# A change to a kernel

A Trainium2 kernel in raw Bass. Each change is traced through the code before it is run; then its result is given, and at the end why.

## The inputs

From the reference program:

~~~python
D_MODEL = 2048
BATCH = 1
SEQ = 512
DEPTH = 1
HEAD_DIM = 64
ATTN_GROUPS = ((128, 1), (512, 4), (2048, 16))
N_ATTN_GROUPS = len(ATTN_GROUPS)
ATTN_HEADS_PER_GROUP = 8
ATTN_HEADS = N_ATTN_GROUPS * ATTN_HEADS_PER_GROUP
ATTN_WIDTH = ATTN_HEADS * HEAD_DIM
ATTN_OUT_WIDTH = ATTN_HEADS_PER_GROUP * HEAD_DIM
ALIBI_MAX_BIAS = 8.0
RWKV_HEADS = 16
RWKV_WIDTH = RWKV_HEADS * HEAD_DIM
DECAY_LORA = 64
ICLR_LORA = 64
GATE_LORA = 160
N_DIRS = 2
N_BRANCHES = 2
RWKV_IN_WIDTH = 3 * RWKV_WIDTH + DECAY_LORA + ICLR_LORA + GATE_LORA
IN_WIDTH = 3 * ATTN_WIDTH + RWKV_IN_WIDTH + N_BRANCHES * D_MODEL
FFN_HIDDEN = -(-8 * D_MODEL // (3 * 256)) * 256
RMS_EPS = 1e-6
GN_EPS = 64e-5
L2_EPS = 1e-12
NEG_INF = -1e30
kernel_name = 'hybrid_dilated_attn_rwkv7_swiglu'
_drawn_inputs = setup_inputs
def setup_inputs(seed: int = 0) -> dict:
    key = jax.random.key(seed)
    ks = jax.random.split(key, 26)
    f32 = jnp.float32
    def nrm(k, shape, scale):
        return jax.random.normal(k, shape, f32) * scale
    L, C = DEPTH, RWKV_WIDTH
    ramp = jnp.linspace(-6.0, -1.0, C, dtype=f32)
    return {
        'x': nrm(ks[0], (BATCH, SEQ, D_MODEL), 1.0),
        'norm1_w': 1.0 + nrm(ks[1], (L, D_MODEL), 0.05),
        'w_in': nrm(ks[2], (L, D_MODEL, IN_WIDTH), D_MODEL ** -0.5),
        'b_gate': nrm(ks[3], (L, N_BRANCHES, D_MODEL), 0.1),
        'q_norm_w': 1.0 + nrm(ks[4], (L, HEAD_DIM), 0.05),
        'k_norm_w': 1.0 + nrm(ks[5], (L, HEAD_DIM), 0.05),
        'shift_mu_prev': jax.random.uniform(ks[6], (L, RWKV_IN_WIDTH), f32, 0.0, 0.5),
        'shift_mu_next': jax.random.uniform(ks[7], (L, RWKV_IN_WIDTH), f32, 0.0, 0.5),
        'decay_w0': ramp + nrm(ks[8], (L, N_DIRS, C), 0.1),
        'decay_w2': nrm(ks[9], (L, N_DIRS, DECAY_LORA, C), 0.5 * DECAY_LORA ** -0.5),
        'iclr_a0': nrm(ks[10], (L, N_DIRS, C), 0.1),
        'iclr_a2': nrm(ks[11], (L, N_DIRS, ICLR_LORA, C), 0.5 * ICLR_LORA ** -0.5),
        'gate_g2': nrm(ks[12], (L, GATE_LORA, C), GATE_LORA ** -0.5),
        'k_k': 0.85 + nrm(ks[13], (L, C), 0.05),
        'k_a': 1.0 + nrm(ks[14], (L, C), 0.05),
        'r_k': nrm(ks[15], (L, RWKV_HEADS, HEAD_DIM), 0.1),
        'ln_x_w': 1.0 + nrm(ks[16], (L, C), 0.05),
        'ln_x_b': nrm(ks[17], (L, C), 0.02),
        'w_branch_attn': nrm(ks[18], (L, ATTN_OUT_WIDTH, D_MODEL), ATTN_OUT_WIDTH ** -0.5),
        'w_branch_rwkv': nrm(ks[19], (L, C, D_MODEL), C ** -0.5),
        'w_out': nrm(ks[20], (L, D_MODEL, D_MODEL), D_MODEL ** -0.5),
        'norm2_w': 1.0 + nrm(ks[21], (L, D_MODEL), 0.05),
        'w_ffn_gate': nrm(ks[22], (L, D_MODEL, FFN_HIDDEN), D_MODEL ** -0.5),
        'w_ffn_up': nrm(ks[23], (L, D_MODEL, FFN_HIDDEN), D_MODEL ** -0.5),
        'w_ffn_down': nrm(ks[24], (L, FFN_HIDDEN, D_MODEL), FFN_HIDDEN ** -0.5),
    }
def setup_inputs(seed=0):
    import zlib
    import numpy as np
    out = dict(_drawn_inputs(seed))
    spreads = {}
    factors = {'b_gate': 4.112,
     'q_norm_w': 8.0,
     'k_norm_w': 8.0,
     'decay_w2': 4.689,
     'iclr_a0': 4.052,
     'k_k': 4.098,
     'k_a': 2.991,
     'ln_x_w': 3.573,
     'ln_x_b': 8.0}
    for name, (base, spread) in spreads.items():
        noise = np.random.default_rng([zlib.crc32(name.encode()), seed]).standard_normal(out[name].shape)
        drawn = base * np.exp(spread * noise) if base else spread * noise
        out[name] = __import__('jax').numpy.asarray(drawn.astype(out[name].dtype))
    for name, factor in factors.items():
        out[name] = (out[name] * factor).astype(out[name].dtype)
    return out
~~~

## The kernel

This version passes the check below. Parts that the changes do not touch are left out, as marked.

~~~python
from contextlib import ExitStack
import numpy as np
import concourse.bass as bass
from concourse import mybir
F32 = mybir.dt.float32
F32R = mybir.dt.float32r
ALU = mybir.AluOpType
ACT = mybir.ActivationFunctionType
AX = mybir.AxisListType
P = 128
SEQ, D_MODEL = 512, 2048
TT = SEQ // P
KD = D_MODEL // P
# ... lines 14 to 22 left out
FFN = 5632
KF = FFN // P
# ... lines 25 to 38 left out
CH = 64
NCH = SEQ // CH
NQ = 4
HALF = 32
PARAMS = {}
# ... lines 44 to 51 left out
N_PARAM_A = PARAMS["w0"][0]
# ... lines 53 to 56 left out
def two_faced(nc, ctx, name, shape):
    with nc.sbuf_tensor(name + "_rounded", shape, F32R) as rounded:
        pass
    return rounded, ctx.enter_context(nc.sbuf_tensor(name + "_plain", shape, F32))
# ... lines 61 to 70 left out
class Step:
    def __init__(self, c, it=0, per=0, outer=0, outer_per=0, loads=0):
        self.c, self.it, self.per, self.outer, self.outer_per = c, it, per, outer, outer_per
        self.slot, self.loads = c % 2, loads
    def count(self, back=0):
# ... lines 76 to 79 left out
def load_slab(sp, g, n, parts):
    if n.c >= 2:
        sp.wait_ge(g.w_lo_ready, n.count(2))
    at = 0
# ... lines 84 to 98 left out
def products(pe, g, n, ks, bank, hi, lo, start=True, stop=True):
# ... lines 100 to 106 left out
def param(g, name, i=0, n=1):
    at = PARAMS[name][0] + i
    return g.params[:, at:at + n]
def scan_masks(pool, g, made_masks):
    c = [0]
    def count(ins):
# ... lines 113 to 118 left out
    count(pool.affine_select(out=sv, in_=sv, compare_op=ALU.not_equal, fill=0.0, base=0,
                             pattern=[[0, NQ], [1, CH]], channel_multiplier=0))
    count(pool.tensor_tensor(g.eyes[:, :], g.ident[:, 0:CH], g.ident[:, CH:2 * CH], ALU.add))
    for j, op in enumerate((ALU.is_gt, ALU.is_ge)):
        count(pool.affine_select(out=g.order[:, j, :], in_=g.order[:, j, :], compare_op=op, fill=0.0, base=CH,
                                 pattern=[[1, CH]], channel_multiplier=-1))
    pool.wait_ge(made_masks, c[0])
    for j, op in enumerate((ALU.is_gt, ALU.is_ge)):
        count(pool.affine_select(out=g.order[0:CH, j, :], in_=g.order[0:CH, j, :], compare_op=op, fill=0.0, base=0,
                                 pattern=[[1, CH]], channel_multiplier=-1))
# ... lines 129 to 167 left out
KH = KD // 2
# ... lines 169 to 214 left out
        for name, which in stages:
# ... lines 216 to 221 left out
def phase_scan(nc, g, a, zt, yt, nb, yb):
    w_in = a["w_in"].rearrange("l (k p) n -> (l p) k n", p=P)
    with ExitStack() as ctx:
        sb = lambda n, s, d=F32: ctx.enter_context(nc.sbuf_tensor(n, s, d))
        sem = nc.alloc_semaphore
# ... lines 227 to 229 left out
        with ExitStack() as early:
            early.enter_context(nc.sbuf_tensor("before_y", [P, 9 * CH], F32))
            y_early = g.y_early = early.enter_context(nc.sbuf_tensor("y_early", [P, 2 * NQ, SEQ], F32))
# ... lines 233 to 246 left out
        low = [sb(f"low{s}", [P, NQ, P]) for s in S2]
# ... lines 248 to 265 left out
        def place(n):
# ... lines 267 to 286 left out
        with nc.Block() as block:
            @block.gpsimd
            def _(pool):
# ... lines 290 to 312 left out
            def _(sp):
                def load(n):
                    s, h, at = place(n)
# ... lines 316 to 333 left out
                for slot in SLOTS:
# ... lines 335 to 337 left out
                    if 0 <= v < NUNIT:
# ... lines 339 to 341 left out
                        if s == 1:
# ... lines 343 to 345 left out
                            for z in S2:
                                src = nb[it % 4, z].rearrange("q (e i) t -> (q e) i t", e=2)
                                for hb in range(2):
                                    at = 8 * (2 * hb + z)
# ... lines 350 to 360 left out
                    if slot % 2 and 0 <= slot + 1 < NUNIT:
# ... lines 362 to 365 left out
                        for s in S2:
# ... lines 367 to 371 left out
                            for hb in range(2):
                                src = yb[it % 2, 8 * (2 * hb + s):8 * (2 * hb + s) + 8, :].rearrange("(q e) (i t) -> e i q t", e=2, t=HALF)
                                for e in range(2):
                                    at = CH * e + HALF * hb
                                    sp.dma_start(d_bd[s][at:at + HALF, :, at:at + HALF], src[e]).then_inc(d_landed[s], 16)
                            for e in range(2):
                                at = CH * e
# ... lines 379 to 386 left out
                    if 0 <= u < NUNIT:
                        s, h, at = place(u)
# ... lines 389 to 404 left out
            def _(act):
# ... lines 406 to 411 left out
                def high(h):
                    if h >= PRE_RAW:
                        act.wait_ge(w_landed[place_of(h, RING)], 16 * ((h - PRE_RAW) // RING + 1))
                    if h >= RING - 1:
                        act.wait_ge(w_used, h - RING + 2)
                    act.copy(hi_half(h), raw_half(w_raw, h)).then_inc(hi_ready, 1)
# ... lines 418 to 489 left out
            def _(dve):
# ... lines 491 to 603 left out
            def _(pe):
# ... lines 605 to 706 left out
                for slot in SLOTS:
                    at, b = tiles_before(slot), bonus_in(slot)
                    c, left = slab_end(slot)
                    for name, which in PE_SLOT:
# ... lines 711 to 716 left out
                        if name in GATE_SHARE:
                            for at in range(at, tiles_after(slot, name)):
                                gate_tile(at, bonuses)
                            at = tiles_after(slot, name)
# ... lines 721 to 734 left out
ATT_PER_PAIR = 6
# ... lines 736 to 742 left out
NLOUT = 4
# ... lines 744 to 759 left out
    p, which = divmod(x - Q0, 3)
# ... lines 761 to 849 left out
def phase_project(nc, g, a, zt, oat):
    w_in = a["w_in"].rearrange("l (k p) n -> (l p) k n", p=P)
    NP = ATTN_HPG // 2
    H = ATTN_HPG
    NH = 2 * N_SLOT
    with ExitStack() as ctx:
        sb = lambda n, s, d=F32: ctx.enter_context(nc.sbuf_tensor(n, s, d))
        ps = lambda n, s: ctx.enter_context(nc.psum_tensor(n, s, F32))
        sem = nc.alloc_semaphore
# ... lines 859 to 914 left out
        def rows(name, src, n):
            at = PARAMS[name][0]
            t, at = (rows_a, at) if at < N_PARAM_A else (rows_b, at - N_PARAM_A)
# ... lines 918 to 921 left out
        for nm, key in (("mu_prev", "shift_mu_prev"), ("mu_next", "shift_mu_next")):
            rows(nm, a[key][:, 0:26 * P].rearrange("l (k p) -> (l k) p", p=P), 26)
            at = PARAMS[nm][0] + 26
            row_loads.append((rows_a[at:at + 1, 0:32], a[key][:, 26 * P:26 * P + 32]))
        for nm, key in (("qn", "q_norm_w"), ("kn", "k_norm_w")):
            at = PARAMS[nm][0]
# ... lines 928 to 947 left out
        with nc.Block() as block:
            @block.sync
            def _(sp):
                def weights(h):
# ... lines 952 to 955 left out
                    col, k = slab_rows(h // 2)[0], (h % 2) * KH
# ... lines 957 to 973 left out
                for t in range(TT):
                    sp.dma_start(x_tok[:, t, :], a["x"][0, t * P:(t + 1) * P, :]).then_inc(x_landed[t], 16)
                    if t == 0:
                        sp.wait_ge(zeroed, 2)
                        dst, src = row_loads[0]
# ... lines 979 to 983 left out
                for s in range(N_SLOT + 2):
# ... lines 985 to 998 left out
                    j, at = divmod(s - A0, ATT_PER_PAIR)
# ... lines 1000 to 1046 left out
            def _(pool):
# ... lines 1048 to 1070 left out
            def _(act):
                def high(h):
                    if h < NH + PRE_HI:
                        act.wait_ge(w_landed[h % RING], 16 * (h // RING + 1))
                        if h >= RING - 1:
                            act.wait_ge(w_used, h - RING + 2)
                        act.copy(hi_half(h), raw_half(w_raw, h)).then_inc(hi_ready, 1)
# ... lines 1078 to 1097 left out
                for s in range(N_SLOT):
                    for name, n in pro_act(s):
# ... lines 1100 to 1107 left out
                        elif name == "take_v0":
                            act.wait_ge(made, PE_DONE["turn_v0", n])
                            act.copy(v_tok[0][:, :, :], pt_ps[:, 0:7, :]).then_inc(taken_act, 1)
                        elif name == "take_v12":
                            act.wait_ge(made, PE_DONE["turn_v12", n])
                            act.copy(v_tok[1][:, :, :], pt_ps[:, 0:4, :])
                            act.copy(v_tok[2][:, :, :], pt_ps[:, 4:8, :]).then_inc(taken_act, 1)
# ... lines 1115 to 1119 left out
                        elif name == "take_p":
                            act.wait_ge(made, PE_DONE["turn_p", n])
                            nb = 8 if att_unit(n)[1] == 0 else 4
                            act.copy(p_t[:, 0:nb, :], pt_ps[:, 0:nb, :]).then_inc(taken_act, 1)
# ... lines 1124 to 1167 left out
                        elif name == "job":
                            kind, z, p = LORA_JOBS[n]
                            src, dst = two_banks(sc_ps)[n % 2], lout[:, n % NLOUT, :]
# ... lines 1171 to 1173 left out
                            if kind == "g":
                                act.copy(dst, src).then_inc(taken_act, 1)
                            else:
                                act.activation(dst, src, ACT.Sigmoid, bias=param(g, "w0" if kind == "w" else "a0", z * 8 + p)).then_inc(taken_act, 1)
# ... lines 1178 to 1181 left out
            def _(dve):
# ... lines 1183 to 1196 left out
                def scale(t):
                    at = 0 if t < TT - 1 else D_MODEL // 2
                    dve.wait_ge(rstd_ready, t + 1)
                    dve.tensor_scalar(x_tok[:, t, at:D_MODEL], x_tok[:, t, at:D_MODEL], rstd[:, t:t + 1], None, ALU.mult).then_inc(scaled_dve, 1)
                def low_h(k):
                    dve.wait_ge(high_ready, k + 1)
                    dve.scalar_tensor_tensor(out=g.h_lo[:, k, :], in0=turn_banks[k % 2][:, :], scalar=param(g, "norm1", k),
                                             in1=g.h_hi[:, k, :].bitcast(F32), op0=ALU.mult, op1=ALU.subtract).then_inc(low_ready, 1)
# ... lines 1205 to 1226 left out
                for s in range(N_SLOT + 1):
                    for name, n in pro_dve(s):
                        if name in ("shift", "take"):
                            dve.wait_ge(w_used, 2 * n + 2)
                            src, rows = bank[n % 2], P
# ... lines 1232 to 1240 left out
                            if name == "take":
                                dve.tensor_copy(o[:, :], src[:, :]).then_inc(taken_dve, 1)
# ... lines 1243 to 1324 left out
                        elif name == "less_top":
# ... lines 1326 to 1329 left out
                            dve.tensor_tensor(m_row[n], m_row[n], m_top, ALU.subtract).then_inc(taken_dve, 1)
# ... lines 1331 to 1352 left out
            def _(pe):
# ... lines 1354 to 1396 left out
                for s in range(1, N_SLOT):
                    k = 0
                    for name, n, tiles in pro_pe(s):
# ... lines 1400 to 1406 left out
                        elif name == "job":
                            kind, z, p = LORA_JOBS[n]
                            o, c = two_banks(sc_ps)[n % 2], slice(p * P, (p + 1) * P)
                            pe.wait_ge(taken_dve, DVE_DONE["low", 4 if kind == "g" else 2])
# ... lines 1411 to 1488 left out
BT = 4
NBLK = KF // BT
NPART = KF
RSLOT = 4
MULTS = ("a12b21", "a11b11", "s1t1", "s2t2", "s3t3", "s4b22", "a22t4")
SUMS = ("t1", "t2", "t3", "t4")
FIRST_PART = 4
CHAIN_BEFORE = {"a12b21": None, "a11b11": None, "s1t1": "a12b21", "s2t2": "a11b11", "s3t3": "s2t2", "s4b22": "s1t1", "a22t4": "s3t3"}
FRESH = ("a12b21", "a11b11", "s1t1")
IN_Y = ("a12b21", "s1t1", "s4b22")
LEFT_OF = {"a11b11": 0, "a22t4": 1, "a12b21": 2, "s1t1": 3, "s2t2": 4, "s3t3": 5, "s4b22": 6}
GOES_TO = {"a12b21": (0, 0), "a11b11": (0, 0), "s1t1": (1, 1), "s2t2": (0, 1), "s3t3": (1, 1), "s4b22": (0, 1), "a22t4": (1, 0)}
def part_of(q):
    return q // 2, MULTS[:FIRST_PART] if q % 2 == 0 else MULTS[FIRST_PART:]
def parts_before(t):
    q = max(t - BT, 0)
    return len(MULTS) * (q // 2) + FIRST_PART * (q % 2)
def slab_unit(t, u):
    return 4 * t + parts_before(t) + u
def mult_unit(n, x):
    j = MULTS.index(x)
    q = 2 * n + (j >= FIRST_PART)
# ... lines 1511 to 1523 stand in the diff
    w_b = a["w_branch_rwkv"].rearrange("l (k p) n -> (l p) k n", p=P)
    w_o = a["w_out"].rearrange("l (k p) n -> (l p) k n", p=P)
    w_g = a["w_ffn_gate"].rearrange("l (k p) n -> (l p) k n", p=P)
    w_u = a["w_ffn_up"].rearrange("l (k p) n -> (l p) k n", p=P)
    w_d = a["w_ffn_down"].rearrange("l (k p) n -> (l p) k n", p=P)
    KA, KB = ATTN_HPG * HEAD_DIM // P, RW // P
    SB, SO = KD, 2 * KD
    HT = SEQ // 2
    NCHUNK = 2 * NBLK
    with ExitStack() as ctx:
        sem = nc.alloc_semaphore
        bank = [ctx.enter_context(nc.psum_tensor(f"f_bank{i}", [P, SEQ], F32)) for i in range(8)]
        hid, plain = two_faced(nc, ctx, "hid", [P, 22, SEQ])
        def lefts(v):
            return v.rearrange("p a n -> p (a n)").rearrange("p (q i n) -> p q i n", q=2, i=len(MULTS))
        hid_plain, sum_plain = plain[:, 14:18, :], plain[:, 18:20, :].rearrange("p a n -> p (a n)")
# ... lines 1540 to 1543 left out
        NP = NPAIR
        sums, y_back, bonus, gate = (g.act_plain[:, k * NP:(k + 1) * NP, :] for k in range(4))
        def wkv(p, n=1):
            t, at = (g.y_early, p) if p < NQ else (sums, p - NQ)
            return t[:, at:at + n, :] if n > 1 else t[:, at, :]
        def backward(p):
            return g.y_early[:, NQ + p, :] if p < NQ else y_back[:, p, :]
        gate_b = g.act_plain[:, KD:2 * KD, :]
# ... lines 1552 to 1564 left out
        act_hi, act_lo = g.act_hi, g.act_lo
        (merged_ready, mhi_ready, mlo_ready, part_ready, gated, mix_used, x2_ready, sq_ready, made_x2, s_ready, root, chain,
         h2hi_ready, h2lo_ready, diag_ready, spread, scaled, upped, sig_ready, gs_ready, hid_ready, turned) = (sem("f_" + n) for n in (
             "merged_ready", "mhi_ready", "mlo_ready", "part_ready", "gated", "mix_used", "x2_ready", "sq_ready", "made_x2",
# ... lines 1569 to 1579 stand in the diff
        xin_landed = [sem(f"f_xin_landed{i}") for i in range(NX)]
        out_stored = sem("f_out_stored")
        (w_ready, mean_made, d_ready, gsq_ready, var_made, gs_done, groot, gchain, gy_ready, bc_made, gn_chain, go_ready, ohi_ready,
# ... lines 1583 to 1591 left out
            return Step(SO + q, loads=FEWER)
        def unit_of(v, i):
            return v[i // 2][:, KH * (i % 2):KH * (i % 2) + KH, :]
# ... lines 1595 to 1600 stand in the diff
        def high(r):
            return unit_of(g.w_hi, r % RSLOT)
        def low(r):
            return unit_of(g.w_lo, r % RSLOT)
        def wait_slot(e, r):
            if r >= RSLOT:
# ... lines 1607 to 1613 stand in the diff
            return v[:, p, i:i + n, :].rearrange("p i n -> p (i n)")
        def by_tokens(c, t):
            return x2[:, 4 * c:4 * c + 4, t * P:(t + 1) * P]
# ... lines 1617 to 1628 left out
        with nc.Block() as block:
            @block.sync
            def _(sp):
# ... lines 1632 to 1678 left out
                for q in range(KD):
                    n = outp(q)
                    c, i = divmod(q, 4)
                    sp.wait_ge(g.w_lo_ready, n.count(2))
# ... lines 1683 to 1690 left out
                def slab_load(t, u):
# ... lines 1692 to 1694 left out
                    else:
                        sp.wait_ge(g.w_lo_ready, outp(KD - 2).count())
                    w, k = (w_g, w_u)[u // 2], KH * (u % 2)
# ... lines 1698 to 1719 stand in the diff
                    if t + 1 < KF:
                        slab_load(t + 1, 0)
                        slab_load(t + 1, 1)
                    n, odd = divmod(t - BT + 1, 2)
                    if not odd and 0 <= n < NCHUNK:
                        for x in ("w21", "w11", "w12", "w22"):
                            right_load(n, x)
                    if t + 1 < KF:
                        slab_load(t + 1, 2)
                        slab_load(t + 1, 3)
                for c in range(2):
                    for x in ("a11b11", "s3t3", "s4b22", "a22t4"):
                        for i in range(2):
                            half, right = GOES_TO[x]
                            t, cols = 2 * (1 - half) + i, 2 * right + c
                            sp.wait_ge(x2_ready, KD + 2 * mult_count(NCHUNK - 2 + c, x) + i - 1)
# ... lines 1736 to 1739 left out
            def _(pe):
                def branch_slab(m):
# ... lines 1742 to 1746 left out
                    hi, lo = (g.oa_hi, g.oa_lo) if m < SB else (g.or_hi, g.or_lo)
                    wh, wl, n = branch_tiles(g.w_hi, m), branch_tiles(g.w_lo, m), branch_place(m)[3]
                    for k in range(n):
                        pe.matmul(bank[m % 4][:, :], wl[:, k, :], hi[:, k, :], start=k == 0, stop=False)
                        pe.matmul(bank[m % 4][:, :], wh[:, k, :], lo[:, k, :], start=False, stop=False)
# ... lines 1752 to 1790 left out
                for q in range(KD):
                    st = outp(q)
                    c, i = divmod(q, 4)
                    pe.wait_ge(g.w_lo_ready, st.count())
# ... lines 1795 to 1818 left out
                def slab_step(t, u, k, stop):
                    r = slab_unit(t, u)
                    o, wh, wl, kk = bank[6 + u // 2][:, :], high(r), low(r), KH * (u % 2) + k
                    pe.matmul(o, wl[:, k, :], act_hi[:, kk, :], start=kk == 0, stop=False)
                    pe.matmul(o, wh[:, k, :], act_lo[:, kk, :], start=False, stop=False)
                    return pe.matmul(o, wh[:, k, :], act_hi[:, kk, :], start=False, stop=stop)
# ... lines 1825 to 1830 left out
                def slab(t, u):
                    slab_ready(t, u)
                    for k in range(KH):
                        ins = slab_step(t, u, k, u % 2 == 1 and k == KH - 1)
                    ins.then_inc(unit_used, 1)
                def mult_bank(x, i):
                    return bank[(4 if x in IN_Y else 0) + i][:, :]
                def mult(n, x):
                    r = mult_unit(n, x)
# ... lines 1840 to 1847 stand in the diff
                            pe.wait_ge(x2_ready, KD + 2 * mult_count(n, before) + i - 1)
                        elif n:
                            pe.wait_ge(x2_ready, KD + 2 * mult_count(n - 1, "s4b22" if x in IN_Y else "a22t4") + i - 1)
                        o = mult_bank(x, i)
                        for p in range(2):
                            ah, al, cols = left_hi[:, p, j, i * P:(i + 1) * P], left_lo[:, p, j, i * P:(i + 1) * P], slice(p * SEQ, (p + 1) * SEQ)
# ... lines 1854 to 1856 left out
                        ins.then_inc(mult_made if i == 0 else unit_used, 1)
                for m in range(4):
                    turn_x2(m)
                for u in range(2):
                    slab_ready(0, u)
                    for kk in range(KH):
                        k = KH * u + kk
# ... lines 1864 to 1867 left out
                    ins.then_inc(unit_used, 1)
# ... lines 1869 to 1876 left out
                for k in range(4, KH):
                    ins = slab_step(0, 2, k, False)
                ins.then_inc(unit_used, 1)
                slab(0, 3)
                for t in range(1, KF + BT):
# ... lines 1882 to 1884 left out
                    if t >= BT:
                        n, mults = part_of(t - BT)
# ... lines 1887 to 1889 left out
            def _(act):
                def high_branch(m):
                    load, _, i, _ = branch_place(m)
# ... lines 1893 to 1896 left out
                    act.copy(branch_tiles(g.w_hi, m), branch_tiles(g.w_raw, m)).then_inc(g.w_hi_ready, 1)
# ... lines 1898 to 1912 left out
                def high_merged(m):
                    act.wait_ge(merged_ready, m + 1)
                    act.copy(act_hi[:, m, :], merged[m % 4]).then_inc(mhi_ready, 1)
# ... lines 1916 to 1918 left out
                for k in range(KA):
                    act.copy(g.oa_hi[:, k, :], oa_f[:, k, :]).then_inc(oa_high, 1)
# ... lines 1921 to 1940 left out
                for p in range(NP):
# ... lines 1942 to 1945 left out
                    act.copy(g.or_hi[:, p, :], go[p % 2]).then_inc(ohi_ready, 1)
# ... lines 1947 to 1969 left out
                def high_slab(t, u):
                    j, r = 4 * t + u, slab_unit(t, u)
                    act.wait_ge(slab_landed[j % 2], 16 * (j // 2 + 1))
                    wait_slot(act, r)
                    act.copy(high(r), slab_raw(j % 2)).then_inc(slab_high, 1)
                for u in range(2):
                    high_slab(0, u)
                act.wait_ge(g.w_used, outp(KD - 1).count())
                for k in range(KD):
                    act.wait_ge(turned, k + 1)
                    act.activation(act_hi[:, k, :], bank[k % 4][:, :], ACT.Copy, scale=param(g, "norm2", k)).then_inc(h2hi_ready, 1)
# ... lines 1981 to 1984 left out
                        square_x2(3)
                def high_right(n, x):
                    r, y = mult_unit(n, x), RIGHT_OF[x]
# ... lines 1988 to 2011 stand in the diff
                        sigmoid(t)
                        high_slab(t + 1, 2)
# ... lines 2014 to 2025 stand in the diff
            @block.gpsimd
            def _(pool):
# ... lines 2028 to 2039 left out
                def low_branch(m):
# ... lines 2041 to 2043 left out
                    pool.tensor_tensor(branch_tiles(g.w_lo, m), branch_tiles(g.w_raw, m), branch_tiles(g.w_hi, m).bitcast(F32),
                                       ALU.subtract).then_inc(g.w_lo_ready, 1)
# ... lines 2046 to 2050 left out
                def low_merged(m):
                    pool.wait_ge(mhi_ready, m + 1)
                    pool.tensor_tensor(act_lo[:, m, :], merged[m % 4], act_hi[:, m, :].bitcast(F32), ALU.subtract).then_inc(mlo_ready, 1)
# ... lines 2054 to 2059 left out
                for p in range(NP):
                    low_branch(9 + p)
                    pool.wait_ge(ohi_ready, p + 1)
                    pool.tensor_tensor(g.or_lo[:, p, :], go[p % 2], g.or_hi[:, p, :].bitcast(F32), ALU.subtract).then_inc(olo_ready, 1)
# ... lines 2064 to 2074 left out
                def low_slab(t, u):
                    j, r = 4 * t + u, slab_unit(t, u)
                    pool.wait_ge(slab_high, j + 1)
                    wait_slot(pool, r)
                    pool.tensor_tensor(low(r), slab_raw(j % 2), high(r).bitcast(F32), ALU.subtract).then_inc(slab_low, 1)
# ... lines 2080 to 2082 left out
                pool.wait_ge(sel_ready, 7)
                pool.wait_ge(s_ready, 1)
                pool.tensor_tensor(rs2[:, 0:TT], ms2, neg_half, ALU.pow).then_inc(root, 1)
# ... lines 2086 to 2091 stand in the diff
                    dve.wait_ge(g.w_used, m + 1)
                    dve.wait_ge(mix_ready, m + 1)
                    dve.tensor_tensor(part[:, m, :], part[:, m, :], bank[m % 4][:, :], ALU.mult).then_inc(part_done, 1)
# ... lines 2095 to 2118 left out
                for k in range(KA):
                    dve.wait_ge(oa_high, k + 1)
                    dve.tensor_tensor(g.oa_lo[:, k, :], oa_f[:, k, :], g.oa_hi[:, k, :].bitcast(F32), ALU.subtract).then_inc(oa_ready, 1)
# ... lines 2122 to 2165 left out
                for n in range(KD):
# ... lines 2167 to 2169 left out
                    else:
                        dve.wait_ge(g.w_used, outp(4 * c + 3).count())
# ... lines 2172 to 2174 left out
                for k in range(KD):
                    dve.wait_ge(h2hi_ready, k + 1)
                    dve.scalar_tensor_tensor(out=act_lo[:, k, :], in0=bank[k % 4][:, :], scalar=param(g, "norm2", k),
                                             in1=act_hi[:, k, :].bitcast(F32), op0=ALU.mult, op1=ALU.subtract).then_inc(h2lo_ready, 1)
# ... lines 2179 to 2198 left out
                def gate_out(t):
                    dve.wait_ge(unit_used, slab_unit(t, 1) + 1)
                    dve.wait_ge(sig_ready, t)
                    dve.tensor_tensor(gate_f, bank[6][:, :], r_one, ALU.mult).then_inc(scaled, 1)
                def gate_times(t):
                    dve.wait_ge(sig_ready, t + 1)
                    dve.tensor_tensor(t_sb, sig, bank[6][:, :], ALU.mult).then_inc(gs_ready, 1)
                def up_out(t):
                    dve.wait_ge(unit_used, slab_unit(t, 3) + 1)
                    dve.wait_ge(gs_ready, t + 1)
                    dve.tensor_tensor(t_sb, t_sb, bank[7][:, :], ALU.mult).then_inc(upped, 1)
                    dve.wait_ge(upped, t + 1)
                    dve.tensor_tensor(hid_plain[:, t % BT, :], t_sb, r_two, ALU.mult).then_inc(hid_ready, 1)
# ... lines 2212 to 2221 stand in the diff
                    dve.wait_ge(left_chain, done + 1)
# ... lines 2223 to 2233 stand in the diff
                    wait_slot(dve, r)
                    dve.tensor_tensor(wide(low(r)), wide(right_raw(raw_places(n)[y])), wide(high(r)).bitcast(F32), ALU.subtract).then_inc(right_low, 1)
                def right_sum(n, y):
                    place = raw_places(n)
# ... lines 2238 to 2246 stand in the diff
                    dve.tensor_tensor(o, i0, i1, ALU.subtract).then_inc(right_summed, 1)
                def take(n, x):
                    half, right = GOES_TO[x]
                    for i in range(2):
                        e = KD + 2 * mult_count(n, x) + i - 2
                        if i == 0:
                            dve.wait_ge(mult_made, mult_count(n, x))
                        else:
                            dve.wait_ge(unit_used, mult_unit(n, x) + 1)
                        dve.wait_ge(x2_ready, e - 1)
# ... lines 2257 to 2263 stand in the diff
                        up_out(t)
                        continue
# ... lines 2266 to 2299 stand in the diff
        zt = nc.dram_tensor("zt", [ROW_END, SEQ], F32, kind="Internal").ap()
        yt = nc.dram_tensor("yt", [2, RW, SEQ], F32, kind="Internal").ap()
        nb = nc.dram_tensor("nb", [4, 2, NQ, P, CH], F32, kind="Internal").ap()
        yb = nc.dram_tensor("yb", [2, HALF, HALF * HALF], F32, kind="Internal").ap()
        sb = lambda n, s, d=F32: ctx.enter_context(nc.sbuf_tensor(n, s, d))
# ... lines 2305 to 2309 left out
        with ExitStack() as c1:
            g.h_hi = c1.enter_context(nc.sbuf_tensor("h_hi", [P, KD, SEQ], F32R))
            g.h_lo = c1.enter_context(nc.sbuf_tensor("h_lo", [P, KD, SEQ], F32R))
            g.ring_lo, g.ring_raw = two_faced(nc, c1, "ring_w", [P, RING * KH, P])
            g.ring_hi = c1.enter_context(nc.sbuf_tensor("ring_w_hi", [P, (RING - 1) * KH, P], F32R))
# ... lines 2315 to 2332 left out
        act, g.act_plain = two_faced(nc, ctx, "act", [P, 2 * KD, SEQ])
        g.act_hi, g.act_lo = act[:, 0:KD, :], act[:, KD:2 * KD, :]
# ... lines 2335 to 2353 left out
~~~

## The check

Each version is built for the chip and then run in the instruction-level simulator with its race detector on. The run must end, and the outputs must be finite and agree with the reference within bounds. A version can fail by a data race, a semaphore race, a deadlock, NaN or inf, wrong values, a read of memory that it has not written, or a refusal by the build. The simulator fills memory that was never written with NaN and refuses most reads of bytes that still belong to an earlier tile.

## Change 1, to the kernel above

~~~diff
--- before.py
+++ after.py
@@ -1511,13 +1511,24 @@
     return 4 * min(q + BT + 1, KF) + len(MULTS) * n + j
 def mult_count(n, x):
     return len(MULTS) * n + MULTS.index(x) + 1
+def low_done(n, x):
+    if n < LATE:
+        return False, mult_count(n, x)
+    if x in LATE_POOL:
+        return True, len(LATE_POOL) * (n - LATE) + LATE_POOL.index(x) + 1
+    return False, len(MULTS) * LATE + len(LATE_DVE) * (n - LATE) + LATE_DVE.index(x) + 1
 def sum_count(n, x):
     return len(SUMS) * n + SUMS.index(x) + 1
 def raw_places(n):
     w21, w11, w12, w22 = range(4)
     for _ in range(n):
         w21, w11, w12, w22 = w12, w22, w11, w21
+    if n == 2 * NBLK - 1:
+        w21, w11, w12, w22 = range(4, 8)
     return {"w21": w21, "w11": w11, "w12": w12, "w22": w22, "t1": w11, "t2": w11, "t3": w12, "t4": w21}
+LATE = 2 * NBLK - 2
+LATE_POOL = ("a12b21", "a11b11", "s3t3", "s4b22")
+LATE_DVE = tuple(x for x in MULTS if x not in LATE_POOL)
 RIGHT_OF = {"a12b21": "w21", "a11b11": "w11", "s1t1": "t1", "s2t2": "t2", "s3t3": "t3", "s4b22": "w22", "a22t4": "t4"}
 def phase_output(nc, g, a, zt, yt, oat, out):
     w_a = a["w_branch_attn"].rearrange("l (k p) n -> (l p) k n", p=P)
@@ -1569,11 +1580,11 @@
              "s_ready", "root", "chain", "h2hi_ready", "h2lo_ready", "diag_ready", "spread", "scaled", "upped", "sig_ready", "gs_ready", "hid_ready",
              "turned"))
         slab_landed = [sem(f"f_slab_landed{i}") for i in range(2)]
-        right_landed = {x: sem("f_landed_" + x) for x in ("w21", "w11", "w12", "w22")}
+        right_landed = {x: [sem(f"f_landed_{x}_{i}") for i in range(2)] for x in ("w21", "w11", "w12", "w22")}
         slab_high, slab_low, unit_used = sem("f_slab_high"), sem("f_slab_low"), sem("f_unit_used")
         right_high, right_low, right_summed = sem("f_right_high"), sem("f_right_low"), sem("f_right_summed")
         left_summed, left_chain, left_high, left_low = (sem("f_left_" + n) for n in ("summed", "chain", "high", "low"))
-        mult_made = sem("f_mult_made")
+        mult_made, late_low = sem("f_mult_made"), sem("f_late_low")
         z_landed = [sem(f"f_z_landed{i}") for i in range(4)]
         zb_landed = [sem(f"f_zb_landed{i}") for i in range(NP)]
         dg_ready, lifted, bg_ready = sem("g_dg_ready"), sem("g_lifted"), sem("g_bg_ready")
@@ -1595,6 +1606,8 @@
         def slab_raw(i):
             return unit_of(g.w_raw, i)
         def right_raw(i):
+            if i >= 4:
+                return g.act_plain[:, KH + 2 * (i - 4):KH + 2 * (i - 4) + 2, :] if i < 6 else g.act_plain[:, KD + KH + 2 * (i - 6):KD + KH + 2 * (i - 6) + 2, :]
             return (unit_of(g.w_raw, 2), unit_of(g.w_raw, 3), plain[:, 20:22, :], g.after_oa[:, 6:8, :])[i]
         def wide(v):
             return v.rearrange("p a n -> p (a n)")
@@ -1607,7 +1620,13 @@
                 e.wait_ge(unit_used, r - RSLOT + 1)
             else:
                 e.wait_ge(g.w_used, outp(KD - 2 + r // 2).count())
-        left_hi, left_lo = lefts(hid[:, 0:7, :]), lefts(hid[:, 7:14, :])
+        def left_pair(b):
+            if b == NBLK - 1:
+                return lefts(act_hi[:, 0:7, :]), lefts(act_lo[:, 0:7, :])
+            return lefts(hid[:, 0:7, :]), lefts(hid[:, 7:14, :])
+        def wait_low(e, n, x):
+            by_pool, count = low_done(n, x)
+            e.wait_ge(late_low if by_pool else right_low, count)
         def left_first(p):
             return wide(hid_plain[:, 2 * p:2 * p + 2, :])
         def left_part(v, p, i, n):
@@ -1698,22 +1717,24 @@
                     sp.dma_start(slab_raw(j % 2), w[:, k:k + KH, t * P:(t + 1) * P]).then_inc(slab_landed[j % 2], 16)
                 def right_load(n, x):
                     place = raw_places(n)[x]
-                    if n:
+                    if n == NCHUNK - 1:
+                        sp.wait_ge(unit_used, slab_unit(KF - 1, 3) + 1)
+                    elif n:
                         if x == "w21":
-                            sp.wait_ge(right_low, mult_count(n - 1, "s3t3"))
+                            wait_low(sp, n - 1, "s3t3")
                         elif x == "w11":
-                            sp.wait_ge(right_low, mult_count(n - 1, "s4b22"))
+                            wait_low(sp, n - 1, "s4b22")
                         elif x == "w12":
                             sp.wait_ge(right_summed, sum_count(n - 1, "t4"))
                         else:
-                            sp.wait_ge(right_low, mult_count(n - 1, "a22t4"))
+                            wait_low(sp, n - 1, "a22t4")
                     elif place < 2:
                         sp.wait_ge(g.w_lo_ready, outp(KD - 1).count())
                     else:
                         sp.wait_ge(chain, 4)
                     b, c = divmod(n, 2)
                     k, col = BT * b + (x[1] == "2"), (2 * (x[2] == "2") + c) * SEQ
-                    sp.dma_start(wide(right_raw(place)).rearrange("p (q n) -> p q n", q=2), w_d[:, k:k + 3:2, col:col + SEQ]).then_inc(right_landed[x], 16)
+                    sp.dma_start(wide(right_raw(place)).rearrange("p (q n) -> p q n", q=2), w_d[:, k:k + 3:2, col:col + SEQ]).then_inc(right_landed[x][n % 2], 16)
                 for u in range(4):
                     slab_load(0, u)
                 for t in range(KF + BT):
@@ -1840,8 +1861,9 @@
                     b, c = divmod(n, 2)
                     if c == 0 and x == MULTS[0]:
                         pe.wait_ge(left_low, 4 * (b + 1))
-                    pe.wait_ge(right_low, mult_count(n, x))
+                    wait_low(pe, n, x)
                     wh, wl, j = wide(high(r)), wide(low(r)), LEFT_OF[x]
+                    left_hi, left_lo = left_pair(b)
                     for i in range(2):
                         before = CHAIN_BEFORE[x]
                         if before is not None:
@@ -1988,24 +2010,27 @@
                     if y in SUMS:
                         act.wait_ge(right_summed, sum_count(n, y))
                     else:
-                        act.wait_ge(right_landed[y], 16 * (n + 1))
+                        act.wait_ge(right_landed[y][n % 2], 16 * (n // 2 + 1))
                     wait_slot(act, r)
                     act.copy(wide(high(r)), wide(right_raw(raw_places(n)[y]))).then_inc(right_high, 1)
                 def sigmoid(t):
                     act.wait_ge(scaled, t + 1)
                     act.activation(sig, gate_f, ACT.Sigmoid).then_inc(sig_ready, 1)
-                def high_left(b):
-                    act.wait_ge(hid_ready, BT * (b + 1))
-                    if b:
+                def high_first(b, p):
+                    act.wait_ge(hid_ready, BT * b + 2 * p + 2)
+                    if b == NBLK - 1:
+                        act.wait_ge(unit_used, slab_unit(KF - 1, 2) + 1)
+                    elif b:
                         act.wait_ge(unit_used, mult_unit(2 * b - 1, MULTS[-1]) + 1)
-                    for p in range(2):
-                        act.copy(left_part(left_hi, p, 0, 3), left_first(p)[:, HT:4 * HT]).then_inc(left_high, 1)
-                    for p in range(2):
-                        act.wait_ge(left_summed, 2 * b + p + 1)
-                        act.copy(left_part(left_hi, p, 3, 4), sum_plain).then_inc(left_high, 1)
+                    act.copy(left_part(left_pair(b)[0], p, 0, 3), left_first(p)[:, HT:4 * HT]).then_inc(left_high, 1)
+                def high_sums(b, p):
+                    act.wait_ge(left_summed, 2 * b + p + 1)
+                    act.copy(left_part(left_pair(b)[0], p, 3, 4), sum_plain).then_inc(left_high, 1)
                 for t in range(KF + BT):
-                    if t >= BT and t % BT == 0:
-                        high_left(t // BT - 1)
+                    if t >= BT and t % BT == 0 and t < KF:
+                        for p in range(2):
+                            high_first(t // BT - 1, p)
+                            high_sums(t // BT - 1, p)
                     if t < BT:
                         high_slab(t + 1, 0)
                         high_slab(t + 1, 1)
@@ -2014,12 +2039,20 @@
                         high_slab(t + 1, 3)
                         continue
                     n, mults = part_of(t - BT)
-                    for x in mults[:2]:
-                        high_right(n, x)
+                    if t != KF:
+                        high_right(n, mults[0])
+                        high_right(n, mults[1])
                     if t < KF:
                         sigmoid(t)
                     for x in mults[2:]:
                         high_right(n, x)
+                    if t == KF - 1:
+                        high_first(NBLK - 1, 0)
+                        high_sums(NBLK - 1, 0)
+                        high_right(n + 1, MULTS[0])
+                        high_first(NBLK - 1, 1)
+                        high_sums(NBLK - 1, 1)
+                        high_right(n + 1, MULTS[1])
                     if t + 1 < KF:
                         for u in range(4):
                             high_slab(t + 1, u)
@@ -2086,6 +2119,12 @@
                 for t in range(1, KF):
                     for u in range(4):
                         low_slab(t, u)
+                for n in range(LATE, NCHUNK):
+                    for x in LATE_POOL:
+                        r, y = mult_unit(n, x), RIGHT_OF[x]
+                        pool.wait_ge(right_high, mult_count(n, x))
+                        wait_slot(pool, r)
+                        pool.tensor_tensor(wide(low(r)), wide(right_raw(raw_places(n)[y])), wide(high(r)).bitcast(F32), ALU.subtract).then_inc(late_low, 1)
             @block.vector
             def _(dve):
                 def gate_attn(m):
@@ -2212,10 +2251,9 @@
                 def left_sums(b, p):
                     v, s1, s2, s3, s4 = left_first(p), *(sum_plain[:, i * HT:(i + 1) * HT] for i in range(4))
                     a2, a1, b2, b1 = (v[:, i * HT:(i + 1) * HT] for i in range(4))
-                    if p == 0:
-                        dve.wait_ge(hid_ready, BT * (b + 1))
+                    dve.wait_ge(hid_ready, BT * b + 2 * p + 2)
                     if b or p:
-                        dve.wait_ge(left_low, 4 * b + (3 if p else 0))
+                        dve.wait_ge(left_low, 4 * b + 2 * p)
                     done = 3 * (2 * b + p)
                     dve.tensor_tensor(s1, a2, b2, ALU.add).then_inc(left_chain, 1)
                     dve.tensor_tensor(s3, a1, a2, ALU.subtract).then_inc(left_chain, 1)
@@ -2223,11 +2261,11 @@
                     dve.tensor_tensor(s2, s1, a1, ALU.subtract).then_inc(left_chain, 1)
                     dve.wait_ge(left_chain, done + 3)
                     dve.tensor_tensor(s4, b1, s2, ALU.subtract).then_inc(left_summed, 1)
-                def low_left(b, i):
-                    p = i % 2
-                    dve.wait_ge(left_high, 4 * b + i + 1)
-                    src, at, k = (left_first(p)[:, HT:4 * HT], 0, 3) if i < 2 else (sum_plain, 3, 4)
-                    dve.tensor_tensor(left_part(left_lo, p, at, k), src, left_part(left_hi, p, at, k).bitcast(F32), ALU.subtract).then_inc(left_low, 1)
+                def low_left(b, p, sums):
+                    dve.wait_ge(left_high, 4 * b + 2 * p + sums + 1)
+                    src, at, k = (sum_plain, 3, 4) if sums else (left_first(p)[:, HT:4 * HT], 0, 3)
+                    hi, lo = left_pair(b)
+                    dve.tensor_tensor(left_part(lo, p, at, k), src, left_part(hi, p, at, k).bitcast(F32), ALU.subtract).then_inc(left_low, 1)
                 def low_right(n, x):
                     r, y = mult_unit(n, x), RIGHT_OF[x]
                     dve.wait_ge(right_high, mult_count(n, x))
@@ -2238,9 +2276,11 @@
                     o, i0, i1, used, other = {"t1": ("t1", "w12", "w11", "a11b11", "w12"), "t2": ("t2", "w22", "t1", "s1t1", "w22"),
                                               "t3": ("t3", "w22", "w12", None, None), "t4": ("t4", "w21", "t2", "s2t2", None)}[y]
                     if used is not None:
-                        dve.wait_ge(right_low, mult_count(n, used))
+                        wait_low(dve, n, used)
+                    if y == "t4":
+                        wait_low(dve, n, "a12b21")
                     if other is not None:
-                        dve.wait_ge(right_landed[other], 16 * (n + 1))
+                        dve.wait_ge(right_landed[other][n % 2], 16 * (n // 2 + 1))
                     if y != "t1":
                         dve.wait_ge(right_summed, sum_count(n, y) - 1)
                     o, i0, i1 = (wide(right_raw(place[v])) for v in (o, i0, i1))
@@ -2257,7 +2297,7 @@
                         v = by_tokens(2 * right + n % 2, 2 * (1 - half) + i)
                         o = bank[(4 if x in IN_Y else 0) + i][:, :].rearrange("p (m f) -> p m f", f=P)
                         dve.tensor_tensor(v, v, o, ALU.add).then_inc(x2_ready, 1)
-                for t in range(KF + BT):
+                for t in range(KF):
                     if t < BT:
                         gate_out(t)
                         gate_times(t)
@@ -2266,34 +2306,60 @@
                     b = t // BT - 1
                     if t % BT == 0:
                         left_sums(b, 0)
-                        low_left(b, 0)
-                        low_left(b, 1)
-                        low_left(b, 2)
+                        low_left(b, 0, 0)
+                        low_left(b, 0, 1)
                         left_sums(b, 1)
+                        low_left(b, 1, 0)
                     n, mults = part_of(t - BT)
                     first = (t - BT) % 2 == 0
                     if not first:
                         right_sum(n, "t4")
                     low_right(n, mults[0])
                     if t % BT == 0:
-                        low_left(b, 3)
+                        low_left(b, 1, 1)
                     low_right(n, mults[1])
                     if first:
                         right_sum(n, "t1")
-                    if t < KF:
-                        gate_out(t)
+                    gate_out(t)
                     low_right(n, mults[2])
                     if first:
                         right_sum(n, "t2")
                         right_sum(n, "t3")
-                    if t < KF:
-                        gate_times(t)
+                    gate_times(t)
                     if first:
                         low_right(n, mults[3])
-                    if t < KF:
+                    if t < KF - 1:
                         up_out(t)
-                    for x in mults:
-                        take(n, x)
+                        for x in mults:
+                            take(n, x)
+                        continue
+                    left_sums(b + 1, 0)
+                    low_left(b + 1, 0, 0)
+                    low_left(b + 1, 0, 1)
+                    up_out(t)
+                    left_sums(b + 1, 1)
+                    take(n, mults[0])
+                    low_left(b + 1, 1, 0)
+                    low_left(b + 1, 1, 1)
+                    take(n, mults[1])
+                    right_sum(n + 1, "t1")
+                    take(n, mults[2])
+                for n in range(LATE, NCHUNK):
+                    low_right(n, "s1t1")
+                    right_sum(n, "t2")
+                    take(n, "a12b21")
+                    low_right(n, "s2t2")
+                    right_sum(n, "t3")
+                    take(n, "a11b11")
+                    right_sum(n, "t4")
+                    take(n, "s1t1")
+                    low_right(n, "a22t4")
+                    take(n, "s2t2")
+                    take(n, "s3t3")
+                    take(n, "s4b22")
+                    if n + 1 < NCHUNK:
+                        right_sum(n + 1, "t1")
+                    take(n, "a22t4")
 def build(nc, a, out):
     g = Shared()
     with ExitStack() as ctx:
~~~

### Trace

1. Hunks in the diff's order.
 - Index helpers: `low_done`, `LATE` = 20, `LATE_POOL`, `LATE_DVE`; `raw_places(21)` becomes places 4..7.
 - `right_landed` splits into two semaphores per block by parity; `late_low` is new.
 - `right_raw` 4..7 maps to `act_plain` tiles 8:10, 10:12, 24:26, 26:28.
 - `left_pair(10)` maps to `act_hi[0:7]`, `act_lo[0:7]`; `wait_low` picks a semaphore.
 - SP: the waits of `right_load`, with a special case for n=21.
 - PE: `wait_low` and `left_pair` in `mult`.
 - ACT: `high_left` splits into `high_first`/`high_sums`; t=43 and t=44 are reordered.
 - Pool: eight late low halves.
 - DVE: `left_sums`, `low_left` and `right_sum` waits; the loop ends at KF; a new LATE loop.

2. Constants: KF=44, BT=4, NBLK=11, NCHUNK=22. `slab_unit(43,3)` = 172+137+3 = 312. Part q=39 (n=19, last three products) takes units 313..315. `mult_unit(20,"a12b21")` = 176+140 = 316, and n=21 starts at 323. With RSLOT 4, unit r waits for `unit_used` >= r-3.

3. Does the new raw space overlap live data? As F32R these bytes are `act_hi[8:12]` and `act_lo[8:12]`. Slab step `kk = KH*(u%2)+k` reads tiles 8..15 only for u=1 and 3, and the last is unit 312. The load of n=21 waits `unit_used` >= `slab_unit(KF - 1, 3) + 1` = 313, which PE raises on completion. `left_pair(10)` covers tiles 0:7 and 16:23, disjoint from 8:12 and 24:28. Shape: two tiles of 512 give 1024 columns, as the DMA view expects.

4. Are `act_hi[0:7]` and `act_lo[0:7]` free when written? Units with u=0 and 2 read tiles 0..7; the last is unit 311. `high_first(10, p)` waits `slab_unit(KF - 1, 2) + 1` = 312. DVE writes `act_lo` only after `left_high` from ACT, so it inherits that order. Block 9 keeps its left operands in `hid`, which PE may still read for n=19. The view 7*512 = 2*7*256 holds, and both tensors are F32R, like `hid`.

5. Landing semaphores. Even n are 0..20, eleven loads; n=20 waits 16*11. Odd n are 1..21, also eleven; n=21 waits 16*11. Can two loads of one parity overlap? SP issues load 21 after load 20's waits, `right_low` for s3t3, s4b22 and a22t4 of 19 and sum t4(19). Those follow every wait on load 19. Loads 20 and 21 may be in flight together, but on different semaphores, which is what the Trainium skill's DMA page asks of in-flight transfers.

6. Counts of low halves. For n<20, DVE signals 7n+j+1 in `MULTS` order. Late DVE order is s1t1, s2t2, a22t4, giving 141..143 and 144..146, matching `LATE_DVE`. Pool issues a12b21, a11b11, s3t3, s4b22 per n, giving `late_low` 1..4 and 5..8. Each semaphore has one incrementing engine.

7. Raw bytes at n=20 and 21. t1 overwrites w11: `right_sum` waits `wait_low(dve, n, "a11b11")`, the Pool reader, which itself follows ACT through `right_high`. t2 overwrites t1 after low s1t1. t4 overwrites w21, read by Pool for a12b21: is that reader now unordered? The added `if y == "t4"` wait closes it. t3 overwrites w12, whose only earlier reader t1 is ordered by `sum_count(n, y) - 1`. w22 is read by Pool and by the sums but never rewritten, because load 21 goes elsewhere. Load 20 reuses places of n=19, whose low halves are all DVE and are waited on.

8. Left block order. ACT signals `left_high` as first0, sums0, first1, sums1; `low_left` waits 4b+2p+sums+1, in the same order. DVE signals `left_low` likewise. `left_sums(b,1)` waits 4b+2, so the low half of sums(b,0), and ACT's read before it, are done with `sum_plain`. For p=0 it waits 4b, all of the previous block. At b=10, `hid_ready` 42 covers tiles 40 and 41; 44 comes after `up_out(43)`.

9. Cycle search at t=43. ACT: high s3t3, s4b22 of 19, `sigmoid(43)`, a22t4, first(10,0), sums(10,0), a12b21(20), first(10,1), sums(10,1), a11b11(20). DVE: t4(19), low s3t3, low s4b22, `gate_out(43)`, low a22t4, `gate_times(43)`, `left_sums(10,0)`, two lows, `up_out(43)`, `left_sums(10,1)`, take s3t3, two lows, take s4b22, t1(20), take a22t4.
 - first(10,0) needs slab (43,2), which rests on DVE work of t=42 and earlier.
 - a12b21(20) needs unit 312 and load 20 of w21, released by low s3t3(19). Both precede.
 - a11b11(20) needs unit 313, the product s3t3(19), whose chain predecessor s2t2(19) was taken at t=42.
 - t1(20) then waits `late_low` 2, which Pool can reach after its last `low_slab`.
 No cycle appears.

10. LATE loop, n=20. s1t1 needs unit 314, the s4b22(19) product, already taken. take a12b21 needs `left_low` 44 and take s4b22(19): met. s2t2 needs unit 315. take a11b11 needs take a22t4(19), issued before the loop. t4 comes before low a22t4. To reach a22t4, ACT passes s3t3 (unit 316), s4b22 (317) and a22t4 (318); take s1t1 has already proved 318 done. take s3t3 and s4b22 use `late_low` 3 and 4. t1(21) needs `late_low` 6: ACT's a12b21(21) needs unit 319 and a11b11(21) needs 320, both taken. Load 21 needs only unit 312.

11. Last trip, n=21: s1t1 is unit 325 and needs 321, done. The remaining steps repeat trip 20, and `if n + 1 < NCHUNK` stops t1. Sum counts run t2, t3, t4, t1(next), in order. ACT at t=44 skips `mults[0]` and `mults[1]`, already made at t=43, so `right_high` stays in `MULTS` order.

12. Takes run in `MULTS` order, so the `x2_ready` totals used by PE and the output stores keep their meaning. PSUM banks 0, 1, 4 and 5 keep their chain waits; banks 6 and 7 see no PE write after slab 43. Pool's late operands are all SBUF, legal for it by the Trainium skill's PSUM page, and have the form of `low_slab`.

13. Five more semaphores are allocated (four from the split, plus `late_low`). The Trainium skill's overview gives 256 per NeuronCore; the total in use sits in left-out lines and cannot be formed. No SBUF tensor is added.

14. No fault was met. The riskiest new access is the load of n=21 into former activation tiles, closed by `sp.wait_ge(unit_used, slab_unit(KF - 1, 3) + 1)`; next is t4 over w21, closed by the a12b21 wait. The forecast is a pass, with the semaphore total and left-out lines as remaining doubt.

Verdict before the run: it passes the check (chance of passing: 84 in 100).

### Result

The version passed the check. It also gave the right result on a Trainium2 chip.

## Why change 1 passed

A near version failed with a semaphore race:

~~~text
SemaphoreRace: SP (I-18271) increments semaphore 132:f_landed_w21 from 336 to 352 and is not ordered after Activation (I-28213)'s wait for it >= 336, which can be met by SP (I-18263) (incremented it to 336) and also by this update: on hardware the wait may pass after either.
~~~

From that version to this one:

~~~diff
--- before.py
+++ after.py
@@ -1581,5 +1581,5 @@
              "turned"))
         slab_landed = [sem(f"f_slab_landed{i}") for i in range(2)]
-        right_landed = {x: sem("f_landed_" + x) for x in ("w21", "w11", "w12", "w22")}
+        right_landed = {x: [sem(f"f_landed_{x}_{i}") for i in range(2)] for x in ("w21", "w11", "w12", "w22")}
         slab_high, slab_low, unit_used = sem("f_slab_high"), sem("f_slab_low"), sem("f_unit_used")
         right_high, right_low, right_summed = sem("f_right_high"), sem("f_right_low"), sem("f_right_summed")
@@ -1735,5 +1735,5 @@
                     b, c = divmod(n, 2)
                     k, col = BT * b + (x[1] == "2"), (2 * (x[2] == "2") + c) * SEQ
-                    sp.dma_start(wide(right_raw(place)).rearrange("p (q n) -> p q n", q=2), w_d[:, k:k + 3:2, col:col + SEQ]).then_inc(right_landed[x], 16)
+                    sp.dma_start(wide(right_raw(place)).rearrange("p (q n) -> p q n", q=2), w_d[:, k:k + 3:2, col:col + SEQ]).then_inc(right_landed[x][n % 2], 16)
                 for u in range(4):
                     slab_load(0, u)
@@ -2011,5 +2011,5 @@
                         act.wait_ge(right_summed, sum_count(n, y))
                     else:
-                        act.wait_ge(right_landed[y], 16 * (n + 1))
+                        act.wait_ge(right_landed[y][n % 2], 16 * (n // 2 + 1))
                     wait_slot(act, r)
                     act.copy(wide(high(r)), wide(right_raw(raw_places(n)[y]))).then_inc(right_high, 1)
@@ -2281,5 +2281,5 @@
                         wait_low(dve, n, "a12b21")
                     if other is not None:
-                        dve.wait_ge(right_landed[other], 16 * (n + 1))
+                        dve.wait_ge(right_landed[other][n % 2], 16 * (n // 2 + 1))
                     if y != "t1":
                         dve.wait_ge(right_summed, sum_count(n, y) - 1)
@@ -2298,5 +2298,5 @@
                         o = bank[(4 if x in IN_Y else 0) + i][:, :].rearrange("p (m f) -> p m f", f=P)
                         dve.tensor_tensor(v, v, o, ALU.add).then_inc(x2_ready, 1)
-                for t in range(KF + BT):
+                for t in range(KF):
                     if t < BT:
                         gate_out(t)
@@ -2305,6 +2305,4 @@
                         continue
                     b = t // BT - 1
-                    if t >= KF:
-                        continue
                     if t % BT == 0:
                         left_sums(b, 0)
~~~

The easiest place to break is the landing count of the last load. `if n == NCHUNK - 1:` replaces the per-operand waits with `sp.wait_ge(unit_used, slab_unit(KF - 1, 3) + 1)`, which is 313. That frees the `act_plain` tiles, but it does not order load 21 after Activation's wait for load 20.

The near version kept one semaphore per block. Load 20 brings `f_landed_w21` to 16*21 = 336 and load 21 to 352. The message names that pair: Activation's wait for >= 336 can be met by either SP update. The rule comes from the message. The Trainium skill's DMA page gives the hardware reason: with two DMAs in flight on one semaphore, the later one's early engine completions can fill the earlier one's count, so each in-flight slot needs its own semaphore.

Here `.then_inc(right_landed[x][n % 2], 16)` sends loads 20 and 21 to different semaphores. Each is waited at 16*11 = 176. Reuse within a parity is ordered: before load 21, SP has passed load 20's waits on the low halves of n=19 and on `sum_count(n - 1, "t4")`, which follow every wait on load 19.

In the earlier passing kernel the single semaphore was protected by those waits under `if n:`, which then applied to load 21 too.

The trace in hindsight. The forecast was right. Step 5 decided it: it saw that loads 20 and 21 may be in flight together, put them on different semaphores, and ordered load 21 after the waits on load 19. Step 14 ranked the bytes of load 21 as riskiest, while the near version failed on that load's count, which step 5 had already closed. Step 13 left the semaphore total open because it sits in left-out lines; the build and run settle that the five added ones fit. The chip run showed the right result separately from the simulator.

To carry over. When a DMA's buffer-reuse wait is loosened so that two loads can be in flight, check that its completion increment is still ordered after the consumer's wait for the previous load or after the increments which that wait counts, or goes to another semaphore. Then check the reuse of each semaphore in turn.
